# A change to a kernel

A Trainium2 kernel in Tile for eight cores. Each change is traced through the code before it is run; then its result is given, and at the end why.

## The inputs

From the reference program:

~~~python
D_MODEL = 1024
BATCH = 1
SEQ = 512
DEPTH = 2
CTX_LEN = 256
GRID_W = 64
N_MIXERS = 2
EXPAND = 2
D_INNER = EXPAND * D_MODEL
MLSTM_HEADS = 4
MLSTM_HEAD_DIM = D_INNER // MLSTM_HEADS
CHUNK = 64
CONV_K = 3
FOURIER_GROUPS = 8
FOURIER_GROUP_DIM = D_INNER // FOURIER_GROUPS
N_MLSTM_LAYERS = (DEPTH + 1) // 2
N_FOURIER_LAYERS = DEPTH // 2
LAST_MLSTM = ((DEPTH - 1) // N_MIXERS) * N_MIXERS
EPS = 1e-6
kernel_name = "mlstm_fourier_hybrid_dit_prefix"
H = MLSTM_HEADS
DH = MLSTM_HEAD_DIM
_drawn_inputs = setup_float32
def setup_float32(seed: int = 0) -> dict:
    key = jax.random.key(0)
    ks = jax.random.split(key, 24)
    nA, nB, E = N_MLSTM_LAYERS, N_FOURIER_LAYERS, D_INNER
    nrm = jax.random.normal
    return {
        "x": nrm(ks[0], (BATCH, SEQ, D_MODEL), jnp.float32),
        "c": nrm(ks[1], (BATCH, D_MODEL), jnp.float32),
        "ctx": nrm(ks[2], (BATCH, CTX_LEN, D_MODEL), jnp.float32),
        "c_ctx": nrm(ks[3], (D_MODEL,), jnp.float32),
        "norm_g": 1.0 + 0.1 * nrm(ks[4], (DEPTH, D_MODEL), jnp.float32),
        "w_ada": nrm(ks[5], (DEPTH, D_MODEL, 3 * D_MODEL), jnp.float32) * D_MODEL ** -0.5,
        "b_ada": 0.02 * nrm(ks[6], (DEPTH, 3 * D_MODEL), jnp.float32),
        "m_w_in": nrm(ks[7], (nA, D_MODEL, 3 * E), jnp.float32) * D_MODEL ** -0.5,
        "m_conv_w": nrm(ks[8], (nA, CONV_K, CONV_K, 1, E), jnp.float32) / CONV_K,
        "m_conv_b": 0.02 * nrm(ks[9], (nA, E), jnp.float32),
        "m_w_q": nrm(ks[10], (nA, H, DH, DH), jnp.float32) * DH ** -0.5,
        "m_w_k": nrm(ks[11], (nA, H, DH, DH), jnp.float32) * DH ** -0.5,
        "m_w_if": nrm(ks[12], (nA, 2, 3, E, 2 * H), jnp.float32) * (3 * E) ** -0.5,
        "m_b_i": 0.1 * nrm(ks[13], (nA, 2, H), jnp.float32),
        "m_b_f": jnp.linspace(3.0, 6.0, H, dtype=jnp.float32) + 0.1 * nrm(ks[14], (nA, 2, H), jnp.float32),
        "m_ln_w": 1.0 + 0.1 * nrm(ks[15], (nA, E), jnp.float32),
        "m_skip": 1.0 + 0.1 * nrm(ks[16], (nA, E), jnp.float32),
        "m_w_out": nrm(ks[17], (nA, E, D_MODEL), jnp.float32) * E ** -0.5,
        "f_w_in": nrm(ks[18], (nB, D_MODEL, 2 * E), jnp.float32) * D_MODEL ** -0.5,
        "f_w_out": nrm(ks[19], (nB, E, D_MODEL), jnp.float32) * E ** -0.5,
        "norm_f": 1.0 + 0.1 * nrm(ks[20], (D_MODEL,), jnp.float32),
    }
def setup_float32(seed=0):
    import zlib
    import numpy as np
    out = dict(_drawn_inputs(seed))
    spreads = {}
    factors = {'m_conv_b': 3.11, 'm_b_i': 25.484}
    for name, (base, spread) in spreads.items():
        noise = np.random.default_rng([zlib.crc32(name.encode()), seed]).standard_normal(out[name].shape)
        drawn = base * np.exp(spread * noise) if base else spread * noise
        out[name] = __import__('jax').numpy.asarray(drawn.astype(out[name].dtype))
    for name, factor in factors.items():
        out[name] = (out[name] * factor).astype(out[name].dtype)
    return out
def setup_inputs():
    return {k: jnp.asarray(v).astype(jnp.bfloat16) for k, v in setup_float32(0).items()}
~~~

## The kernel

This version passes the check below. Parts that the changes do not touch are left out, as marked.

~~~python
import numpy as np
from contextlib import ExitStack
from concourse import mybir
import concourse.bass as bass
from concourse.replica_groups import get_cc_xor_peer_info
BF = mybir.dt.bfloat16
F32 = mybir.dt.float32
ALU = mybir.AluOpType
ACT = mybir.ActivationFunctionType
AX = mybir.AxisListType
G = [list(range(8))]
ALL = ("core_a", "core_b", "hbm")
HEAD = ("core_a", "core_b")
EPS = 1e-6
def input_shard_spec():
    return {
        "w_ada": (None, None, ALL),
        "b_ada": (None, ALL),
        "m_conv_w": (None, None, None, None, HEAD),
        "m_conv_b": (None, HEAD),
        "m_w_q": (None, HEAD, None, None),
        "m_w_k": (None, HEAD, None, None),
        "m_w_if": (None, None, None, HEAD, None),
        "m_b_i": (None, None, HEAD),
        "m_b_f": (None, None, HEAD),
        "m_ln_w": (None, HEAD),
        "m_skip": (None, HEAD),
        "m_w_out": (None, HEAD, None),
# ... lines 29 to 46 left out
    ev = 2 * np.pi * np.outer(n, n) / 256.0
# ... lines 48 to 53 left out
    sel = np.zeros((2, 64, 2, 2, 129), np.float32)
    parc = np.zeros((2, 128, 4), np.float32)
# ... lines 56 to 60 left out
        for tt in range(2):
# ... lines 62 to 64 left out
def kernel(tc, ins, outs):
# ... lines 66 to 77 left out
    par = pid % 2
    hd = pid // 2
    hf = pid // 4
    out = outs[0]
    POOL = mybir.EngineType.Pool
    with ExitStack() as es:
        es.enter_context(tc.manual_schedule(engines={mybir.EngineType.PE, mybir.EngineType.DVE, mybir.EngineType.Activation}))
        sb = es.enter_context(tc.tile_pool(name="sb", bufs=1))
        pp = es.enter_context(tc.tile_pool(name="pp", bufs=8, space=bass.MemoryType.PSUM))
        def T(shape, dt, name, **kw):
            return sb.tile(shape, dt, name=name, **kw)
        def PS(shape, dt=F32, name="ps"):
            return pp.tile(shape, dt, name=name, tag="ps")
        mm = nc.tensor.matmul
        V, A, P, S = nc.vector, nc.scalar, nc.gpsimd, nc.sync
        def after_(x, y):
            tc.add_manual_dep(x.ins, y.ins.name, mybir.DependencyInfo(mybir.DependencyClass.Sync, mybir.DependencyReason.DATA), reason="")
        def ld(o, i, eng=None, after=None):
            r = (eng or S).dma_start(out=o, in_=i)
            if after is not None:
                after_(r, after)
            return r
        def gather(dst, src, **kw):
            with tc.collective(replica_groups=G, shared_outs=[dst], sems=1) as cc:
                inc = cc.remote_dma_broadcast_einops(dst, src, remote_sem=cc.sems[0], **kw)
                trig = cc.last_trigger
                cc.wait_inc(cc.sems[0], inc, acquire=[dst])
            return trig
        def swap(cc, sem, dst, src):
            inc = 0
            for arm in tc.SwitchCoreId([POOL], n=128):
                peer = get_cc_xor_peer_info(arm.logical, 1)
                inc = bin(peer.peer_dma_mask).count("1")
                cc.remote_dma_fused([bass.RemoteDMATransfer(
                    dma_engine_mask=peer.peer_dma_mask, srcs=[src],
                    dsts=[bass.Dst(dst, rid=peer.peer_routing_id, pnc=peer.peer_pid, write_sem=sem.sem)],
                    alu_op=bass.HOSTGEN_ALU_COPY)])
            return inc
# ... lines 116 to 130 left out
        idb = T([128, 128], BF, "idb")
# ... lines 132 to 134 left out
        parc = T([128, 4], F32, "parc")
# ... lines 136 to 141 left out
        w_in = ins["m_w_in"][0]
        wx = T([128, 8, 512], BF, "wx", tag="wx")
        wo = T([128, 8, 512], BF, "wo", tag="wo")
        wz = T([128, 8, 512], BF, "wz", tag="wz")
        def wx_load(h, after=None):
            ld(wx[:, 4 * h:4 * h + 4], w_in[512 * h:512 * h + 512, bass.ds(hd * 512, 512)].rearrange("(k p) c -> p k c", p=128), after=after)
        wx_load(0)
        ld(vecb[:, 0, 0:8], ins["norm_g"][0].rearrange("(k p) -> p k", p=128))
        ssg = [T([128, 2], F32, f"ss{i}") for i in range(2)]
        V.memset(ssg[1][:], 1.0)
        mhalf = T([128, 4], F32, "mhalf")
        V.memset(mhalf[:], -0.5)
# ... lines 154 to 157 left out
        onb = T([128, 128], BF, "onb")
# ... lines 159 to 161 left out
        acol = T([128, 2, 32], F32, "acol")
# ... lines 163 to 165 left out
        def rsq(ap, n):
            P.tensor_tensor(ap, ap, mhalf[0:ap.shape[0], 0:n], ALU.pow)
        def warm(n, l, rhs):
            wps = PS([128, 512], name="wps")
            for _ in range(n):
                mm(wps[:], l, rhs, start=True, stop=True)
# ... lines 172 to 181 left out
        cwf = T([128, 9, 4], F32, "cwf")
        diag = T([128, 9, 4, 128], BF, "diag", tag="d9")
        gsc = T([128, 8, 2], F32, "gsc")
        adaf = ada[:].rearrange("p r a b -> p (r a) b")
        def sq_v(i):
            n = np_[i]
            V.scalar_tensor_tensor(junk[0:n, 1, :], xn[0:n, i, :], 1.0, xn[0:n, i, :], ALU.mult, ALU.mult, accum_out=ssg[i // 2][0:n, i % 2:i % 2 + 1])
        def sq_a(i):
            A.activation(junk[:, 0, :], xn[:, i, :], ACT.Square, accum_out=ssg[i // 2][:, i % 2:i % 2 + 1])
        def rstd_x(g):
            V.tensor_scalar(ssg[g][:], ssg[g][:], 1.0 / 1024, EPS, ALU.mult, ALU.add)
            rsq(ssg[g][:], 2)
        def xhat(i):
            n = np_[i]
            V.tensor_scalar(xh[0:n, i, :], xn[0:n, i, :], ssg[i // 2][0:n, i % 2:i % 2 + 1], None, ALU.mult)
        def tr_x(i, k):
            n = np_[i]
            nc.tensor.transpose(hps[k // 2][:, k % 2, cof[i]:cof[i] + n], xh[0:n, i, 128 * k:128 * k + 128], idb[0:n, 0:n])
# ... lines 200 to 203 left out
        rstd_x(0)
        sq_v(2)
        sq_a(3)
        xhat(0)
        V.tensor_scalar(ssg[1][:], ssg[1][:], 1.0 / 1024, EPS, ALU.mult, ALU.add)
        rsq(ssg[1][:], 2)
        xhat(1)
        ps = PS([128, 3, 2])
        for t3 in range(3):
# ... lines 213 to 224 left out
        trig = gather(ada[:], ada_mine[:], repeat="R p a b -> S p R a b")
        V.tensor_copy(cwf[:], cw[:])
        V.tensor_copy(cvf[:], cvec[:])
        wx_load(1, after=trig)
        ld(vecb[:, 1, 0:8], ins["norm_g"][1].rearrange("(k p) -> p k", p=128), after=trig)
        ld(vecb[:, 1, 8:11], ins["b_ada"][1].rearrange("(k p) -> p k", p=128), after=trig)
        wif = T([128, 6, 4, 8], BF, "wif")
        ld(wif[:].rearrange("p a j g -> p a (j g)"), ins["m_w_if"][0].rearrange("r a (p j) g -> p (r a) (j g)", j=4), after=trig)
        bif = T([128, 2, 2], BF, "bif")
        ld(bif[:, 0, :], ins["m_b_i"][0].rearrange("r h -> (r h)").partition_broadcast(128), after=trig)
        ld(bif[:, 1, :], ins["m_b_f"][0].rearrange("r h -> (r h)").partition_broadcast(128), after=trig)
        wq = T([128, 4, 512], BF, "wq", tag="wq")
        wk = T([128, 4, 512], BF, "wk", tag="wk")
        ld(wk[:], ins["m_w_k"][0, 0].rearrange("(p j) e -> p j e", j=4), after=trig)
        ld(wq[:], ins["m_w_q"][0, 0].rearrange("(p j) e -> p j e", j=4), after=trig)
        for tap in range(6):
            V.tensor_scalar(diag[:, tap, 0, :], idb[:], cwf[:, tap, 0:1], None, ALU.mult)
        for j in (2, 3):
            for tap in range(9):
                dl = P.tensor_scalar(diag[:, tap, j, :], idb[:], cwf[:, tap, j:j + 1], None, ALU.mult)
# ... lines 245 to 248 left out
            V.scalar_tensor_tensor(gsc[:, :, b], adaf[:, 8:16, b], 1.0, vecb[:, 0, 0:8], ALU.add, ALU.mult)
        for k in range(8):
            ps = hps[k // 2][:, k % 2]
            if k in (0, 2, 3, 5, 7):
                V.tensor_scalar(hT[:, k, 0:320], ps[:, 0:320], gsc[:, k, 0:1], adaf[:, k, 0:1], ALU.mult, ALU.add)
                V.tensor_scalar(hT[:, k, 320:450], ps[:, 320:450], gsc[:, k, 1:2], adaf[:, k, 1:2], ALU.mult, ALU.add)
            else:
                A.activation(hT[:, k, 0:320], ps[:, 0:320], ACT.Identity, scale=gsc[:, k, 0:1], bias=adaf[:, k, 0:1])
                A.activation(hT[:, k, 320:450], ps[:, 320:450], ACT.Identity, scale=gsc[:, k, 1:2], bias=adaf[:, k, 1:2])
        for tap in range(6, 9):
            V.tensor_scalar(diag[:, tap, 0, :], idb[:], cwf[:, tap, 0:1], None, ALU.mult)
        g0c = T([128, 1], F32, "g0c")
        V.tensor_copy(g0c[:], adaf[:, bass.ds(16 + pid, 1), 0])
        gwdep = True
        gw = T([128, 3, 4, 4, 2, 2, 2], BF, "gw")
        for kind in range(3):
# ... lines 265 to 273 left out
        sel = T([64, 2, 2, 129], F32, "sel", tag="sel")
# ... lines 275 to 280 left out
        identf, upperf, lowerf, onesf, revf = (cf[:, 128 * i:128 * i + 128] for i in range(5))
# ... lines 282 to 286 left out
        qt = T([128, 4, 384], BF, "qt")
        ktp = T([128, 4, 384], BF, "ktp")
# ... lines 289 to 292 left out
        def dve_conv(ops):
            for o in ops:
                if o < 9:
                    src, dst, wc = xp[:, 1, o // 3:o // 3 + 4, o % 3:o % 3 + 64], al, cwf[:, o, 1:2]
                else:
                    src, dst, wc = cp[:, 1, o - 9:o + 119], acc[:, 256:384], cwf[:, o - 6, 1:2]
                if o in (0, 9):
                    V.tensor_scalar(dst, src, wc, None, ALU.mult)
                else:
                    V.scalar_tensor_tensor(dst, src, wc, dst, ALU.mult, ALU.add)
# ... lines 303 to 319 left out
        def xm_tile(j, i):
            o = 128 * i if i < 2 else 322
            return xmA[:, j, o:o + 128]
        dve_conv(range(5, 12))
        def conv(j):
            ps = PS([128, 384])
            for tap in range(9):
                dr, dc = tap // 3, tap % 3
                mm(ps[:, 0:256].rearrange("p (r c) -> p r c", c=64), diag[:, tap, j, :], xp[:, j, dr:dr + 4, dc:dc + 64], start=(tap == 0), stop=(tap == 8))
            for dc in range(3):
                mm(ps[:, 256:384], diag[:, 3 + dc, j, :], cp[:, j, dc:dc + 128], start=(dc == 0), stop=(dc == 2))
            A.activation(xc[:, j, :], ps[:], ACT.Silu, bias=cvf[:, 0, j:j + 1])
        conv(0)
        grec = T([128, 8, 12], F32, "grec")
# ... lines 334 to 344 left out
        conv(2)
        A.activation(xc[:, 1, :], acc[:], ACT.Silu, bias=cvf[:, 0, 1:2])
        conv(3)
        lnq = T([128, 2, 4], F32, "lnq")
        V.tensor_scalar(lnq[:, 0, :], cvf[:, 1, :], 0.25, None, ALU.mult)
        V.tensor_scalar(lnq[:, 1, :], cvf[:, 2, :], 0.5, None, ALU.mult)
        for w, dst in ((wk, kt), (wq, qt)):
# ... lines 352 to 354 left out
                    mm(kps[je][:], v[:, jd, :, je], xc[:, jd, :], start=(jd == 0), stop=(jd == 3))
            for je in range(4):
                sc_ = 512.0 ** -0.5 if dst is kt else 1.0
                if je % 2 == 0:
                    A.mul(dst[:, je, :], kps[je][:], sc_)
                else:
                    V.tensor_scalar(dst[:, je, :], kps[je][:], sc_, None, ALU.mult)
# ... lines 362 to 364 left out
        def ada1_mm():
            for t3 in range(3):
                for k in range(8):
                    mm(ada1p[:, t3:t3 + 1], wada[1][:, k, 128 * t3:128 * t3 + 128], csil[:, 0, k:k + 1], start=(k == 0), stop=(k == 7))
        gps = PS([128, 3, 32])
        n = 0
        for kind in (2, 1, 0):
            if kind == 0:
                ada1_mm()
            for j in range(4):
                for i in range(3):
                    l = xm_tile(j, i) if kind == 2 else (qt, kt)[kind][:, j, 128 * i:128 * i + 128]
                    mm(gps[:, i, :], l, gwf[:, kind, j, :], start=(n == 0), stop=(n == 35))
                    n += 1
        gsrc = T([128, 8, 3, 4], F32, "gsrc")
        V.tensor_copy(gsrc[:], gps[:].rearrange("p i (s c) -> p s i c", s=8))
        inc_g = cc.remote_dma_broadcast_einops(grec[:], gsrc[:].rearrange("p s i c -> p s (i c)"), remote_sem=cc.sems[2], rearrange="R p S c -> S p R c")
        trig2 = cc.last_trigger
        V.tensor_tensor(ada1m[:], ada1p[:], vecb[:, 1, 8:11], ALU.add)
        cc.remote_dma_broadcast_einops(ada1[:], ada1m[:], remote_sem=cc.sems[3], repeat="R p a -> S p R a")
        cc.wait_inc(cc.sems[2], inc_g, acquire=[grec[:]])
        cc.wait_inc(cc.sems[1], inc_k, acquire=[ktp[:]])
        cc.wait_inc(cc.sems[0], inc_v, acquire=[vtp[:]])
# ... lines 388 to 390 left out
        wu = T([128, 8, 256], BF, "wu", tag="wq")
# ... lines 392 to 395 left out
        xs = T([128, 4, 128], BF, "xs")
        ld(xs[:], ins["x"][0][:, bass.ds(pid * 128, 128)].rearrange("(i p) d -> p i d", p=128), after=trig2)
        wout = T([128, 4, 1024], BF, "wout", tag="wq2")
        ld(wout[:], ins["m_w_out"][0].rearrange("(p j) d -> p j d", j=4), after=trig2)
        seqm = T([128, 2, 2, 512], BF, "seqm")
# ... lines 401 to 411 left out
        def score(ps, ii, t, i):
            for j in range(4):
                mm(ps[:, ii, :], t[:, j, 128 * i:128 * i + 128], qt[:, j, 0:256], start=(j == 0), stop=(j == 3))
        scp = [PS([128, 2, 256]) for _ in range(2)]
        score(scp[0], 0, kt, 0)
        score(scp[0], 1, kt, 1)
        score(scp[1], 0, kt, 2)
        score(scp[1], 1, ktp, 2)
        zsb = T([128, 4, 256], BF, "zsb", tag="zsb")
        ttb = T([128, 2, 2, 256], BF, "ttb")
        g1t = T([128, 4, 256], BF, "g1t", tag="g1t")
        g2t = T([128, 4, 256], BF, "g2t", tag="g2t")
        def proj(w, j2, ps=None, lo=0, hi=16):
            v = w[:].rearrange("p k (q j) -> p k q j", j=4)
            if ps is None:
                ps = PS([128, 2, 256])
            for jj, k in [(a // 8, a % 8) for a in range(lo, hi)]:
                    mm(ps[:, jj, :], v[:, k, :, 2 * j2 + jj], hT[:, k, 0:256], start=(k == 0), stop=(k == 7))
            return ps
        gs = T([128, 2, 3, 2, 2], F32, "gs")
        V.tensor_reduce(gs[:].rearrange("q p i d t -> q p (i d t)"), grec[:].rearrange("q (h p) c -> q p c h", p=2), AX.X, ALU.add)
        gk = T([128, 2, 2, 6], F32, "gk")
        for t in (1, 0):
            for d in range(2):
                b3 = bif[:, t, d:d + 1]
                cs = gs[:, :, 2, d, t]
                ls = gs[:, :, 0:2, d, t]
                if d == 1:
                    cs, ls = cs[:, ::-1], ls[:, ::-1, ::-1]
                V.tensor_tensor(gk[:, t, d, 0:2], cs, b3.to_broadcast([128, 2]), ALU.add)
                V.tensor_tensor(gk[:, t, d, 2:6].rearrange("q (p i) -> q p i", i=2), ls, b3.unsqueeze(2).to_broadcast([128, 2, 2]), ALU.add)
        sp = spp[:, 1:13].rearrange("p (d k) -> p d k", d=2)
        A.activation(sp, gk[:, 1], ACT.Softplus, scale=-1.0)
        A.activation(dmy[:, 1:2], spp[:, 1:2], ACT.Exp)
# ... lines 446 to 450 left out
            mm(fps[:, d, :], upperf if d == 0 else lowerf, sp[:, d, :], start=(d == 0), stop=False)
        mm(fps[:].rearrange("p d k -> p (d k)"), onesf, px[:].rearrange("p d k -> p (d k)"), start=False, stop=True)
        V.tensor_tensor(acol[:, :, 0:6], gk[:, 0], fps[:], ALU.add)
        arow = PS([64, 128])
        mm(arow[0:32, :], acol[:, 0, :], identf, start=True, stop=True)
        mm(arow[32:64, :], acol[:, 1, :], revf, start=True, stop=True)
        A.copy(sT[:, 0:2], scp[1][:])
        sc3 = PS([128, 2, 256])
        score(sc3, 0, ktp, 0)
        fc = T([128, 2, 6], F32, "fc")
        V.tensor_copy(fc[:], fps[:])
        ac = T([128, 2, 6], F32, "ac")
        V.tensor_copy(ac[:, 0, 0:1], acol[:, 0, bass.ds(par, 1)])
        V.tensor_copy(ac[:, 0, 1:2], acol[:, 0, bass.ds(1 - par, 1)])
        V.tensor_scalar(ac[:, 0, 2:4], acol[:, 0, bass.ds(4 - 2 * par, 2)], parc[:, 2:3], None, ALU.add)
        sc = T([64, 128], F32, "sc")
        V.tensor_tensor_scan(sc[:], arow[:], zr[:], 0.0, ALU.max, ALU.max)
        dg = T([64, 64], F32, "dg")
        V.tensor_scalar(dg[:], identf[0:64, 0:64], sc[:, 127:128], None, ALU.mult)
        cps = PS([64, 64])
        mm(cps[:], blkf, dg[:], start=True, stop=True)
        score(sc3, 1, ktp, 1)
        zp0 = proj(wz, 0, None, 0, 3)
        A.copy(sT[:, 2:4], sc3[:])
        V.tensor_copy(ac[:, 0, 4:6], acol[:, 0, bass.ds(2 + 2 * par, 2)])
        V.tensor_copy(ac[:, 1, 0:1], acol[:, 1, bass.ds(1 - par, 1)])
        V.tensor_copy(ac[:, 1, 1:2], acol[:, 1, bass.ds(par, 1)])
        V.tensor_scalar(ac[:, 1, 2:4], acol[:, 1, bass.ds(2 + 2 * par, 2)][:, ::-1], parc[:, 3:4], None, ALU.add)
        V.tensor_copy(ac[:, 1, 4:6], acol[:, 1, bass.ds(4 - 2 * par, 2)][:, ::-1])
        car = T([64, 1], F32, "car")
        V.tensor_reduce(car[:], cps[:], AX.X, ALU.max)
        mrow = T([64, 128], F32, "mrow")
        V.tensor_scalar(mrow[:], sc[:], car[:], None, ALU.max)
        mrev = T([64, 128], F32, "mrev")
        V.tensor_copy(mrev[:], mrow[:, ::-1])
        mcp = PS([128, 2, 2])
        mbp = [0, 0]
        for d in range(2):
            src = mrow if d == 0 else mrev
# ... lines 490 to 497 left out
        sh1 = T([128, 8, 128], BF, "sh1", tag="sh1")
# ... lines 499 to 503 left out
        def weights(d):
            f = 1 + d
            for i in range(4):
                A.activation(wT_[:, d, i, :], mbp[d][:], ACT.Exp, bias=ac[:, d, i:i + 1])
                if i % 2 == 1:
                    V.tensor_tensor(pT[:, d, i - 1:i + 1], sT[:, i - 1:i + 1], wT_[:, d, i - 1:i + 1], ALU.mult)
            if d == 0:
                A.activation(wO[:, d, 0:2, :].rearrange("p u t -> p (u t)"), mbp[d][:], ACT.Exp, bias=ac[:, d, 4:5])
                A.activation(wO[:, d, 3, :], mbp[d][:, 128:256], ACT.Exp, bias=ac[:, d, 5:6])
            else:
                A.activation(wO[:, d, 2:4, :].rearrange("p u t -> p (u t)"), mbp[d][:], ACT.Exp, bias=ac[:, d, 5:6])
                A.activation(wO[:, d, 0, :], mbp[d][:, 0:128], ACT.Exp, bias=ac[:, d, 4:5])
            V.tensor_tensor(pO[:, d, f, :], sO[:, f, :], wO[:, d, f, :], ALU.mult)
            V.scalar_tensor_tensor(pO[:, d, 0::3, :], wO[:, d, 0::3, :], 1.0, sOm[:, d], ALU.min, ALU.mult)
        for d in range(2):
            src = mrow if d == 0 else mrev
            mm(mcp[:, d, :], src[:], sel[:, d, :, 128], start=True, stop=True)
        proj(wz, 0, zp0, 3, 16)
        zp1 = proj(wz, 1)
        weights(0)
        nv = T([128, 2, 2], F32, "nv")
        V.tensor_tensor(nv[:, 0, :], mcp[:, 0, :], fc[:, 0, bass.ds(2 + 2 * par, 2)], ALU.add)
        V.tensor_tensor(nv[:, 1, :], mcp[:, 1, :], fc[:, 1, bass.ds(4 - 2 * par, 2)][:, ::-1], ALU.add)
        def zev(j2, ps):
            js = slice(2 * j2, 2 * j2 + 2)
            A.activation(ttb[:, j2], ps[:], ACT.Tanh, scale=0.5)
            V.scalar_tensor_tensor(zsb[:, js, :], ttb[:, j2], 1.0, ps[:], ALU.add, ALU.mult)
        zl = T([128, 4, 256], BF, "zl")
        def oev_a(j2, ps):
            A.activation(ttb[:, j2], ps[:], ACT.Tanh, scale=0.5)
        def oev_v(j2):
            js = slice(2 * j2, 2 * j2 + 2)
            V.scalar_tensor_tensor(g1t[:, js, :], ttb[:, j2], 1.0, zl[:, js, :], ALU.add, ALU.mult)
        def g2(j):
            V.scalar_tensor_tensor(g2t[:, j, :], xc[:, j, 0:256], lnq[:, 1, j:j + 1], zsb[:, j, :], ALU.mult, ALU.mult)
        weights(1)
# ... lines 540 to 547 left out
        def wz2_scale(ks):
            for k in ks:
                A.activation(wz2[:, k, :], wzz[:, k, :], ACT.Copy, scale=gsc1[:, k:k + 1])
# ... lines 551 to 560 left out
        yt = [T([128, 4, 128], BF, f"yt{tt}") for tt in range(2)]
        def pv_mm(tt, d, dps):
            ps = PS([128, 512])
            ts = slice(128 * tt, 128 * tt + 128)
            ops = [(pT[:, d, 0, ts], vt[:, 2]), (pT[:, d, 1, ts], vtp[:, 2]), (pT[:, d, 2, ts], vtp[:, 0]), (pT[:, d, 3, ts], vtp[:, 1])]
            if (d, tt) in ((0, 1), (1, 0)):
                ops.append((pO[:, d, 1 + d, :], vt[:, d]))
            ops.append((pO[:, d, 3 * tt, :], vt[:, tt]))
            m = len(ops) - 1
            for n, (l, rr) in enumerate(ops):
                mm(dps[:, d:d + 1], l, ob[:], start=(n == 0), stop=(n == m))
                mm(ps[:], l, rr, start=(n == 0), stop=(n == m))
            return ps
        def den(tt, dps):
            rd = rden[tt][:]
            V.scalar_tensor_tensor(rd, dps[:], -1.0, clampv[:, :, tt], ALU.mult, ALU.max)
            V.tensor_tensor(rd, dps[:], rd, ALU.max)
            V.reciprocal(rd, rd)
        def norm1(tt, ps):
            V.scalar_tensor_tensor(hs[tt][:], ps[:], rden[tt][:, 1:2], hs[tt][:], ALU.mult, ALU.add)
            V.bn_stats(st[tt][:], hs[tt][:])
            V.bn_aggr(mv[tt][:], st[tt][:])
            V.tensor_scalar(mv[tt][:, 1:2], mv[tt][:, 1:2], EPS, None, ALU.add)
            rsq(mv[tt][:, 1:2], 1)
        def norm2(tt):
            V.tensor_scalar(hn[tt][:], hs[tt][:], mv[tt][:, 0:1], mv[tt][:, 1:2], ALU.subtract, ALU.mult)
        def wu2_scale(ks):
            for k in ks:
                V.tensor_scalar(wu2[:, k, :], wu[:, k, :], gsc1[:, k:k + 1], None, ALU.mult)
        def hnT(tt):
            ps = PS([128, 4, 128], BF)
            for j in range(4):
                nc.tensor.transpose(ps[:, j, :], hn[tt][:, 128 * j:128 * j + 128], idb[:])
            return ps
        def yt_ev(tt, ps):
            V.tensor_tensor(yt[tt][:], ps[:], g1t[:, :, 128 * tt:128 * tt + 128], ALU.mult)
            V.tensor_tensor(yt[tt][:], yt[tt][:], g2t[:, :, 128 * tt:128 * tt + 128], ALU.add)
        dps = [0, 0]
        dps[0] = PS([128, 2])
        pv00 = pv_mm(0, 0, dps[0])
        pv01 = pv_mm(0, 1, dps[0])
        dps[1] = PS([128, 2])
        pv10 = pv_mm(1, 0, dps[1])
        pv11 = pv_mm(1, 1, dps[1])
        op0 = proj(wo, 0)
        op1 = proj(wo, 1)
        g2(0)
        g2(1)
        den(0, dps[0])
# ... lines 610 to 613 left out
        den(1, dps[1])
        A.activation(hs[1][:], pv10[:], ACT.Copy, scale=rden[1][:, 0:1])
        norm2(0)
        norm1(1, pv11)
        oev_a(0, op0)
        oev_v(0)
        norm2(1)
        oev_a(1, op1)
        xsT = T([128, 4, 128], F32, "xsT", tag="wqk")
        psx = PS([128, 4, 128], BF)
        for i in range(4):
            nc.tensor.transpose(psx[:, i, :], xs[:, i, :], idb[:])
        shu = T([128, 256], F32, "shu")
        g1b = T([128, 512], BF, "g1b")
        shz = T([128, 2], F32, "shz")
        wzv = wzz[:].rearrange("p k (q j) -> p k q j", j=2)
        hT0 = hnT(0)
        psh = PS([128, 256])
        for k in range(8):
            mm(psh[:], sh1[:, k, :], wu[:, k, :], start=(k == 0), stop=(k == 7))
        hT1 = hnT(1)
        psg = PS([128, 512])
        for k in range(4):
            mm(psg[:, 128 * k:128 * k + 128], onb[:], dg1[:, k, :], start=True, stop=True)
        oev_v(1)
        yt_ev(0, hT0)
        yt_ev(1, hT1)
        A.copy(xsT[:], psx[:])
        A.copy(shu[:], psh[:])
        A.copy(g1b[:], psg[:])
        yps = [T([128, 8, 128], BF, f"yps{tt}", tag=f"yps{tt}") for tt in range(2)]
        yr = [T([128, 8, 128], BF, f"yr{tt}", tag=f"yr{tt}") for tt in range(2)]
        def w_out(tt):
            for hh in range(2):
                ps = PS([128, 512])
                for j in range(4):
                    mm(ps[:], yt[tt][:, j, :], wout[:, j, 512 * hh:512 * hh + 512], start=(j == 0), stop=(j == 3))
                dst = yps[tt][:, 4 * hh:4 * hh + 4, :].rearrange("p s c -> p (s c)")
                if hh == 0:
                    A.copy(dst, ps[:])
                else:
                    V.tensor_copy(dst, ps[:])
        def wf_scale(i, h):
            w = wf[i][:].rearrange("p r j d -> p (r j) d")[:, 4 * h:4 * h + 4]
            V.tensor_tensor(w, w, g1b[:].unsqueeze(1).to_broadcast([128, 4, 512]), ALU.mult)
# ... lines 659 to 664 left out
        cc = ycc.__enter__()
        w_out(0)
        inc = cc.remote_dma_broadcast_einops(yr[0][:], yps[0][:], remote_sem=cc.sems[0], rearrange="R p S c -> S p R c")
        wf_scale(0, 0)
        w_out(1)
        cc.remote_dma_broadcast_einops(yr[1][:], yps[1][:], remote_sem=cc.sems[1], rearrange="R p S c -> S p R c")
        wz2_scale(range(4))
        wu2_scale(range(8))
        psz_ = PS([128, 2])
        for j in range(2):
            for k in range(8):
                mm(psz_[:, j:j + 1], wzv[:, k, :, j], sh1[:, k, 0:1], start=(k == 0), stop=(k == 7))
        for tt in range(2):
            cc.wait_inc(cc.sems[tt], inc, acquire=[yr[tt][:]])
        def x1_sum(tt):
            ps = PS([128, 256])
            for u in range(2):
                for h in range(4):
                    mm(ps[:, 128 * u:128 * u + 128], yr[tt][:, 2 * h + u, :], idb[:], start=(h == 0), stop=(h == 3))
            V.scalar_tensor_tensor(x1s[tt][:].rearrange("p (u t) -> p u t", u=2), ps[:].rearrange("p (u t) -> p u t", u=2), g0c[:], xsT[:].rearrange("p (u w) t -> p w u t", u=2)[:, tt], ALU.mult, ALU.add)
            cc.remote_dma_broadcast_einops(x1a[:, tt], x1s[tt][:], remote_sem=cc.sems[2 + 2 * tt], repeat="R p c -> S p R c")
            A.activation(sq[:, tt], x1s[tt][:], ACT.Square)
        def x1_sq(tt):
            ssp = PS([128, 2])
            for u in range(2):
                mm(ssp[:, u:u + 1], sq[:, tt, 128 * u:128 * u + 128], ob[:], start=True, stop=True)
            V.tensor_copy(x1q[tt][:], ssp[:])
            cc.remote_dma_broadcast_einops(ssa[:, tt], x1q[tt][:], remote_sem=cc.sems[3 + 2 * tt], repeat="R p c -> S p R c")
        x1_sum(0)
        x1_sum(1)
        V.tensor_copy(shz[:], psz_[:])
        x1_sq(0)
        x1_sq(1)
        A.activation(dmy[:, 2:3], sq[:, 1, 0:1], ACT.Silu)
        wz2_scale(range(4, 8))
        warm(2, idb[:], seqm[:, 0, 0, :])
        for tt in range(2):
            cc.wait_inc(cc.sems[2 + 2 * tt], 16, acquire=[x1a[:, tt]])
            cc.wait_inc(cc.sems[3 + 2 * tt], 16, acquire=[ssa[:, tt]])
# ... lines 704 to 706 left out
        r1 = [T([128, 2], F32, f"r1{tt}") for tt in range(2)]
        un = T([128, 2, 2, 256], BF, "un", tag="g2t")
        upm = T([128, 2, 2, 256], BF, "upm")
        zact = T([128, 2, 2, 2, 128], BF, "zact")
        rb = T([128, 2, 2, 128], F32, "rb")
        dgr = T([128, 2, 2, 128], F32, "dgr", tag="sel")
        ztb = T([128, 4, 256], F32, "ztb", tag="wT_")
        wz2v = wz2[:].rearrange("p k (q j) -> p k q j", j=2)
        psu, psz, rps = [0, 0], [0, 0], [0, 0]
        def r_chain(tt):
            V.tensor_reduce(r1[tt][:], ssa[:, tt].rearrange("p r u -> p u r"), AX.X, ALU.add)
            V.tensor_scalar(r1[tt][:], r1[tt][:], 1.0 / 1024, EPS, ALU.mult, ALU.add)
            rsq(r1[tt][:], 2)
        def r_diag(tt):
            for u in range(2):
                V.tensor_scalar(dgr[:, tt, u, :], identf, r1[tt][:, u:u + 1], None, ALU.mult)
        def u_mm(tt):
            psu[tt] = PS([128, 2, 256])
            for u in range(2):
                for k in range(8):
                    mm(psu[tt][:, u, :], x1a[:, tt, k, 128 * u:128 * u + 128], wu2[:, k, :], start=(k == 0), stop=(k == 7))
        def u_ev(tt):
            for u in range(2):
                V.scalar_tensor_tensor(un[:, tt, u, :], psu[tt][:, u, :], r1[tt][:, u:u + 1], shu[:], ALU.mult, ALU.add)
            V.tensor_tensor(upm[:, 0, tt, :], un[:, tt, 0, :], un[:, tt, 1, :], ALU.add)
            V.tensor_tensor(upm[:, 1, tt, :], un[:, tt, 0, :], un[:, tt, 1, :], ALU.subtract)
        def z_mm(tt, j):
            if j == 0:
                psz[tt] = PS([128, 2, 256])
            for k in range(8):
                mm(psz[tt][:, j, :], wz2v[:, k, :, j], x1a[:, tt, k, 0:256], start=(k == 0), stop=(k == 7))
        def r_mm(tt):
            rps[tt] = PS([128, 2, 128])
            for u in range(2):
                mm(rps[tt][:, u, :], onesf, dgr[:, tt, u, :], start=True, stop=True)
            A.copy(rb[:, tt], rps[tt][:])
        def z_ev(tt, js=(0, 1)):
            for j in js:
                zt = ztb[:, 2 * tt + j].rearrange("p (u t) -> p u t", u=2)
                V.tensor_tensor(zt, psz[tt][:, j, :].rearrange("p (u t) -> p u t", u=2), rb[:, tt], ALU.mult)
                A.activation(zact[:, j, :, tt, :], zt, ACT.Silu, bias=shz[:, j:j + 1])
# ... lines 748 to 811 left out
        fall = [T([128, 8, 256], BF, f"fall{i}", tag=("hT", "wT_")[i]) for i in range(2)]
        ob4 = [[T([128, 2, 2, 256], BF, f"ob4{i}{q}", tag=("wO", "pO", "yps0", "yps1")[2 * i + q]) for q in range(2)] for i in range(2)]
# ... lines 814 to 824 left out
        rf = T([128, 4], F32, "rf")
        V.tensor_reduce(rf[:], sfa[:].rearrange("p (h q) i -> p q h i", h=2), AX.XY, ALU.add)
        A.activation(rf[:], rf[:], ACT.Sqrt, scale=1.0 / 1024, bias=epst[:])
        V.reciprocal(rf[:], rf[:])
        for i in range(2):
            for q in range(4):
                fv, ov = fall[i][:, q::4, :], ob4[i][q // 2][:, q % 2]
                if q != 3:
                    V.tensor_scalar(ov, fv, rf[:, q:q + 1], None, ALU.mult)
                else:
                    A.activation(ov, fv, ACT.Copy, scale=rf[:, q:q + 1])
        ov = out[0].rearrange("(q t) (h i c) -> i q t h c", t=128, i=2, c=256)
        for i in range(2):
            for b in range(2):
                for h in range(2):
                    ld(ov[i, 2 * b:2 * b + 2, :, h, :].rearrange("q t c -> t q c"), ob4[i][b][:, :, h, :], (S, A)[h])
~~~

## The check

Each version is built for the chip and then run in the instruction-level simulator with its race detector on. The run must end, and the outputs must be finite and agree with the reference within bounds. A version can fail by a data race, a semaphore race, a deadlock, NaN or inf, wrong values, a read of memory that it has not written, or a refusal by the build. The simulator fills memory that was never written with NaN and refuses most reads of bytes that still belong to an earlier tile. Tile gives a tile its slot at its first write; tiles of one tag take their slots in the order in which the code first writes them, while other ready work may be reordered; a deadlock over slots is found when the kernel is built.

## Change 1, to the kernel above

~~~diff
--- before.py
+++ after.py
@@ -21,8 +21,6 @@
         "m_w_q": (None, HEAD, None, None),
         "m_w_k": (None, HEAD, None, None),
         "m_w_if": (None, None, None, HEAD, None),
-        "m_b_i": (None, None, HEAD),
-        "m_b_f": (None, None, HEAD),
         "m_ln_w": (None, HEAD),
         "m_skip": (None, HEAD),
         "m_w_out": (None, HEAD, None),
@@ -230,15 +228,13 @@
         ld(vecb[:, 1, 8:11], ins["b_ada"][1].rearrange("(k p) -> p k", p=128), after=trig)
         wif = T([128, 6, 4, 8], BF, "wif")
         ld(wif[:].rearrange("p a j g -> p a (j g)"), ins["m_w_if"][0].rearrange("r a (p j) g -> p (r a) (j g)", j=4), after=trig)
-        bif = T([128, 2, 2], BF, "bif")
-        ld(bif[:, 0, :], ins["m_b_i"][0].rearrange("r h -> (r h)").partition_broadcast(128), after=trig)
-        ld(bif[:, 1, :], ins["m_b_f"][0].rearrange("r h -> (r h)").partition_broadcast(128), after=trig)
+        bif = T([128, 2, 2, 4], BF, "bif")
+        ld(bif[:, 0].rearrange("p r h -> p (r h)"), ins["m_b_i"][0].rearrange("r h -> (r h)").partition_broadcast(128), after=trig)
+        ld(bif[:, 1].rearrange("p r h -> p (r h)"), ins["m_b_f"][0].rearrange("r h -> (r h)").partition_broadcast(128), after=trig)
         wq = T([128, 4, 512], BF, "wq", tag="wq")
         wk = T([128, 4, 512], BF, "wk", tag="wk")
         ld(wk[:], ins["m_w_k"][0, 0].rearrange("(p j) e -> p j e", j=4), after=trig)
         ld(wq[:], ins["m_w_q"][0, 0].rearrange("(p j) e -> p j e", j=4), after=trig)
-        for tap in range(6):
-            V.tensor_scalar(diag[:, tap, 0, :], idb[:], cwf[:, tap, 0:1], None, ALU.mult)
         for j in (2, 3):
             for tap in range(9):
                 dl = P.tensor_scalar(diag[:, tap, j, :], idb[:], cwf[:, tap, j:j + 1], None, ALU.mult)
@@ -255,7 +251,7 @@
             else:
                 A.activation(hT[:, k, 0:320], ps[:, 0:320], ACT.Identity, scale=gsc[:, k, 0:1], bias=adaf[:, k, 0:1])
                 A.activation(hT[:, k, 320:450], ps[:, 320:450], ACT.Identity, scale=gsc[:, k, 1:2], bias=adaf[:, k, 1:2])
-        for tap in range(6, 9):
+        for tap in range(9):
             V.tensor_scalar(diag[:, tap, 0, :], idb[:], cwf[:, tap, 0:1], None, ALU.mult)
         g0c = T([128, 1], F32, "g0c")
         V.tensor_copy(g0c[:], adaf[:, bass.ds(16 + pid, 1), 0])
@@ -345,6 +341,9 @@
         conv(2)
         A.activation(xc[:, 1, :], acc[:], ACT.Silu, bias=cvf[:, 0, 1:2])
         conv(3)
+        bsc = T([128, 8, 4], F32, "bsc")
+        for u in range(2):
+            V.tensor_scalar(bsc[:].rearrange("p (h u) (d t) -> p u t d h", u=2, d=2)[:, u], bif[:], 0.25, None, ALU.mult)
         lnq = T([128, 2, 4], F32, "lnq")
         V.tensor_scalar(lnq[:, 0, :], cvf[:, 1, :], 0.25, None, ALU.mult)
         V.tensor_scalar(lnq[:, 1, :], cvf[:, 2, :], 0.5, None, ALU.mult)
@@ -355,7 +354,7 @@
                     mm(kps[je][:], v[:, jd, :, je], xc[:, jd, :], start=(jd == 0), stop=(jd == 3))
             for je in range(4):
                 sc_ = 512.0 ** -0.5 if dst is kt else 1.0
-                if je % 2 == 0:
+                if je % 2 == (dst is qt):
                     A.mul(dst[:, je, :], kps[je][:], sc_)
                 else:
                     V.tensor_scalar(dst[:, je, :], kps[je][:], sc_, None, ALU.mult)
@@ -369,15 +368,14 @@
         gps = PS([128, 3, 32])
         n = 0
         for kind in (2, 1, 0):
-            if kind == 0:
-                ada1_mm()
             for j in range(4):
                 for i in range(3):
                     l = xm_tile(j, i) if kind == 2 else (qt, kt)[kind][:, j, 128 * i:128 * i + 128]
                     mm(gps[:, i, :], l, gwf[:, kind, j, :], start=(n == 0), stop=(n == 35))
                     n += 1
+        ada1_mm()
         gsrc = T([128, 8, 3, 4], F32, "gsrc")
-        V.tensor_copy(gsrc[:], gps[:].rearrange("p i (s c) -> p s i c", s=8))
+        V.tensor_tensor(gsrc[:], gps[:].rearrange("p i (s c) -> p s i c", s=8), bsc[:].unsqueeze(2).to_broadcast([128, 8, 3, 4]), ALU.add)
         inc_g = cc.remote_dma_broadcast_einops(grec[:], gsrc[:].rearrange("p s i c -> p s (i c)"), remote_sem=cc.sems[2], rearrange="R p S c -> S p R c")
         trig2 = cc.last_trigger
         V.tensor_tensor(ada1m[:], ada1p[:], vecb[:, 1, 8:11], ALU.add)
@@ -428,18 +426,14 @@
             for jj, k in [(a // 8, a % 8) for a in range(lo, hi)]:
                     mm(ps[:, jj, :], v[:, k, :, 2 * j2 + jj], hT[:, k, 0:256], start=(k == 0), stop=(k == 7))
             return ps
-        gs = T([128, 2, 3, 2, 2], F32, "gs")
-        V.tensor_reduce(gs[:].rearrange("q p i d t -> q p (i d t)"), grec[:].rearrange("q (h p) c -> q p c h", p=2), AX.X, ALU.add)
         gk = T([128, 2, 2, 6], F32, "gk")
-        for t in (1, 0):
-            for d in range(2):
-                b3 = bif[:, t, d:d + 1]
-                cs = gs[:, :, 2, d, t]
-                ls = gs[:, :, 0:2, d, t]
-                if d == 1:
-                    cs, ls = cs[:, ::-1], ls[:, ::-1, ::-1]
-                V.tensor_tensor(gk[:, t, d, 0:2], cs, b3.to_broadcast([128, 2]), ALU.add)
-                V.tensor_tensor(gk[:, t, d, 2:6].rearrange("q (p i) -> q p i", i=2), ls, b3.unsqueeze(2).to_broadcast([128, 2, 2]), ALU.add)
+        gv = grec[:].rearrange("q (h p) (i d t) -> q d t p i h", p=2, d=2, t=2)
+        for d in range(2):
+            cs, ls = gv[:, d, :, :, 2], gv[:, d, :, :, 0:2]
+            if d == 1:
+                cs, ls = cs[:, :, ::-1], ls[:, :, ::-1, ::-1]
+            V.tensor_reduce(gk[:, :, d, 0:2], cs, AX.X, ALU.add)
+            V.tensor_reduce(gk[:, :, d, 2:6].rearrange("q t (p i) -> q t p i", i=2), ls, AX.X, ALU.add)
         sp = spp[:, 1:13].rearrange("p (d k) -> p d k", d=2)
         A.activation(sp, gk[:, 1], ACT.Softplus, scale=-1.0)
         A.activation(dmy[:, 1:2], spp[:, 1:2], ACT.Exp)
@@ -451,18 +445,19 @@
             mm(fps[:, d, :], upperf if d == 0 else lowerf, sp[:, d, :], start=(d == 0), stop=False)
         mm(fps[:].rearrange("p d k -> p (d k)"), onesf, px[:].rearrange("p d k -> p (d k)"), start=False, stop=True)
         V.tensor_tensor(acol[:, :, 0:6], gk[:, 0], fps[:], ALU.add)
+        zp0 = proj(wz, 0, None, 0, 3)
         arow = PS([64, 128])
         mm(arow[0:32, :], acol[:, 0, :], identf, start=True, stop=True)
         mm(arow[32:64, :], acol[:, 1, :], revf, start=True, stop=True)
         A.copy(sT[:, 0:2], scp[1][:])
         sc3 = PS([128, 2, 256])
         score(sc3, 0, ktp, 0)
+        proj(wz, 0, zp0, 3, 6)
         fc = T([128, 2, 6], F32, "fc")
         V.tensor_copy(fc[:], fps[:])
         ac = T([128, 2, 6], F32, "ac")
         V.tensor_copy(ac[:, 0, 0:1], acol[:, 0, bass.ds(par, 1)])
         V.tensor_copy(ac[:, 0, 1:2], acol[:, 0, bass.ds(1 - par, 1)])
-        V.tensor_scalar(ac[:, 0, 2:4], acol[:, 0, bass.ds(4 - 2 * par, 2)], parc[:, 2:3], None, ALU.add)
         sc = T([64, 128], F32, "sc")
         V.tensor_tensor_scan(sc[:], arow[:], zr[:], 0.0, ALU.max, ALU.max)
         dg = T([64, 64], F32, "dg")
@@ -470,19 +465,19 @@
         cps = PS([64, 64])
         mm(cps[:], blkf, dg[:], start=True, stop=True)
         score(sc3, 1, ktp, 1)
-        zp0 = proj(wz, 0, None, 0, 3)
         A.copy(sT[:, 2:4], sc3[:])
-        V.tensor_copy(ac[:, 0, 4:6], acol[:, 0, bass.ds(2 + 2 * par, 2)])
-        V.tensor_copy(ac[:, 1, 0:1], acol[:, 1, bass.ds(1 - par, 1)])
-        V.tensor_copy(ac[:, 1, 1:2], acol[:, 1, bass.ds(par, 1)])
-        V.tensor_scalar(ac[:, 1, 2:4], acol[:, 1, bass.ds(2 + 2 * par, 2)][:, ::-1], parc[:, 3:4], None, ALU.add)
-        V.tensor_copy(ac[:, 1, 4:6], acol[:, 1, bass.ds(4 - 2 * par, 2)][:, ::-1])
         car = T([64, 1], F32, "car")
         V.tensor_reduce(car[:], cps[:], AX.X, ALU.max)
         mrow = T([64, 128], F32, "mrow")
         V.tensor_scalar(mrow[:], sc[:], car[:], None, ALU.max)
         mrev = T([64, 128], F32, "mrev")
         V.tensor_copy(mrev[:], mrow[:, ::-1])
+        V.tensor_copy(ac[:, 0, 4:6], acol[:, 0, bass.ds(2 + 2 * par, 2)])
+        V.tensor_scalar(ac[:, 0, 2:4], acol[:, 0, bass.ds(4 - 2 * par, 2)], parc[:, 2:3], None, ALU.add)
+        V.tensor_copy(ac[:, 1, 0:1], acol[:, 1, bass.ds(1 - par, 1)])
+        V.tensor_copy(ac[:, 1, 1:2], acol[:, 1, bass.ds(par, 1)])
+        V.tensor_scalar(ac[:, 1, 2:4], acol[:, 1, bass.ds(2 + 2 * par, 2)][:, ::-1], parc[:, 3:4], None, ALU.add)
+        V.tensor_copy(ac[:, 1, 4:6], acol[:, 1, bass.ds(4 - 2 * par, 2)][:, ::-1])
         mcp = PS([128, 2, 2])
         mbp = [0, 0]
         for d in range(2):
@@ -518,7 +513,7 @@
         for d in range(2):
             src = mrow if d == 0 else mrev
             mm(mcp[:, d, :], src[:], sel[:, d, :, 128], start=True, stop=True)
-        proj(wz, 0, zp0, 3, 16)
+        proj(wz, 0, zp0, 6, 16)
         zp1 = proj(wz, 1)
         weights(0)
         nv = T([128, 2, 2], F32, "nv")
@@ -531,9 +526,9 @@
         zl = T([128, 4, 256], BF, "zl")
         def oev_a(j2, ps):
             A.activation(ttb[:, j2], ps[:], ACT.Tanh, scale=0.5)
-        def oev_v(j2):
-            js = slice(2 * j2, 2 * j2 + 2)
-            V.scalar_tensor_tensor(g1t[:, js, :], ttb[:, j2], 1.0, zl[:, js, :], ALU.add, ALU.mult)
+        hz = [T([128, 4, 128], BF, f"hz{tt}") for tt in range(2)]
+        def hz_ev(tt, ps):
+            V.tensor_tensor(hz[tt][:], ps[:], zl[:, :, 128 * tt:128 * tt + 128], ALU.mult)
         def g2(j):
             V.scalar_tensor_tensor(g2t[:, j, :], xc[:, j, 0:256], lnq[:, 1, j:j + 1], zsb[:, j, :], ALU.mult, ALU.mult)
         weights(1)
@@ -592,9 +587,10 @@
             for j in range(4):
                 nc.tensor.transpose(ps[:, j, :], hn[tt][:, 128 * j:128 * j + 128], idb[:])
             return ps
-        def yt_ev(tt, ps):
-            V.tensor_tensor(yt[tt][:], ps[:], g1t[:, :, 128 * tt:128 * tt + 128], ALU.mult)
-            V.tensor_tensor(yt[tt][:], yt[tt][:], g2t[:, :, 128 * tt:128 * tt + 128], ALU.add)
+        def yt_ev(tt, j2):
+            js, ts = slice(2 * j2, 2 * j2 + 2), slice(128 * tt, 128 * tt + 128)
+            V.scalar_tensor_tensor(hz[tt][:, js], ttb[:, j2, :, ts], 1.0, hz[tt][:, js], ALU.add, ALU.mult)
+            V.tensor_tensor(yt[tt][:, js], hz[tt][:, js], g2t[:, js, ts], ALU.add)
         dps = [0, 0]
         dps[0] = PS([128, 2])
         pv00 = pv_mm(0, 0, dps[0])
@@ -603,6 +599,10 @@
         pv10 = pv_mm(1, 0, dps[1])
         pv11 = pv_mm(1, 1, dps[1])
         op0 = proj(wo, 0)
+        psx = PS([128, 4, 128], BF)
+        for i in range(4):
+            nc.tensor.transpose(psx[:, i, :], xs[:, i, :], idb[:])
+        hT0 = hnT(0)
         op1 = proj(wo, 1)
         g2(0)
         g2(1)
@@ -616,18 +616,15 @@
         norm2(0)
         norm1(1, pv11)
         oev_a(0, op0)
-        oev_v(0)
+        hz_ev(0, hT0)
+        yt_ev(0, 0)
         norm2(1)
         oev_a(1, op1)
         xsT = T([128, 4, 128], F32, "xsT", tag="wqk")
-        psx = PS([128, 4, 128], BF)
-        for i in range(4):
-            nc.tensor.transpose(psx[:, i, :], xs[:, i, :], idb[:])
         shu = T([128, 256], F32, "shu")
         g1b = T([128, 512], BF, "g1b")
         shz = T([128, 2], F32, "shz")
         wzv = wzz[:].rearrange("p k (q j) -> p k q j", j=2)
-        hT0 = hnT(0)
         psh = PS([128, 256])
         for k in range(8):
             mm(psh[:], sh1[:, k, :], wu[:, k, :], start=(k == 0), stop=(k == 7))
@@ -635,24 +632,22 @@
         psg = PS([128, 512])
         for k in range(4):
             mm(psg[:, 128 * k:128 * k + 128], onb[:], dg1[:, k, :], start=True, stop=True)
-        oev_v(1)
-        yt_ev(0, hT0)
-        yt_ev(1, hT1)
+        yt_ev(0, 1)
+        hz_ev(1, hT1)
+        yt_ev(1, 0)
+        yt_ev(1, 1)
+        wu2_scale(range(8))
         A.copy(xsT[:], psx[:])
         A.copy(shu[:], psh[:])
         A.copy(g1b[:], psg[:])
         yps = [T([128, 8, 128], BF, f"yps{tt}", tag=f"yps{tt}") for tt in range(2)]
         yr = [T([128, 8, 128], BF, f"yr{tt}", tag=f"yr{tt}") for tt in range(2)]
         def w_out(tt):
-            for hh in range(2):
-                ps = PS([128, 512])
+            for lo, n, ev in ((0, 512, A.copy), (512, 256, V.tensor_copy), (768, 256, A.copy)):
+                ps = PS([128, n])
                 for j in range(4):
-                    mm(ps[:], yt[tt][:, j, :], wout[:, j, 512 * hh:512 * hh + 512], start=(j == 0), stop=(j == 3))
-                dst = yps[tt][:, 4 * hh:4 * hh + 4, :].rearrange("p s c -> p (s c)")
-                if hh == 0:
-                    A.copy(dst, ps[:])
-                else:
-                    V.tensor_copy(dst, ps[:])
+                    mm(ps[:], yt[tt][:, j, :], wout[:, j, lo:lo + n], start=(j == 0), stop=(j == 3))
+                ev(yps[tt][:].rearrange("p s c -> p (s c)")[:, lo:lo + n], ps[:])
         def wf_scale(i, h):
             w = wf[i][:].rearrange("p r j d -> p (r j) d")[:, 4 * h:4 * h + 4]
             V.tensor_tensor(w, w, g1b[:].unsqueeze(1).to_broadcast([128, 4, 512]), ALU.mult)
@@ -669,7 +664,6 @@
         w_out(1)
         cc.remote_dma_broadcast_einops(yr[1][:], yps[1][:], remote_sem=cc.sems[1], rearrange="R p S c -> S p R c")
         wz2_scale(range(4))
-        wu2_scale(range(8))
         psz_ = PS([128, 2])
         for j in range(2):
             for k in range(8):
@@ -709,7 +703,7 @@
         upm = T([128, 2, 2, 256], BF, "upm")
         zact = T([128, 2, 2, 2, 128], BF, "zact")
         rb = T([128, 2, 2, 128], F32, "rb")
-        dgr = T([128, 2, 2, 128], F32, "dgr", tag="sel")
+        dgr = T([128, 2, 2, 128], BF, "dgr", tag="sel")
         ztb = T([128, 4, 256], F32, "ztb", tag="wT_")
         wz2v = wz2[:].rearrange("p k (q j) -> p k q j", j=2)
         psu, psz, rps = [0, 0], [0, 0], [0, 0]
@@ -719,7 +713,7 @@
             rsq(r1[tt][:], 2)
         def r_diag(tt):
             for u in range(2):
-                V.tensor_scalar(dgr[:, tt, u, :], identf, r1[tt][:, u:u + 1], None, ALU.mult)
+                V.tensor_scalar(dgr[:, tt, u, :], idb[:], r1[tt][:, u:u + 1], None, ALU.mult)
         def u_mm(tt):
             psu[tt] = PS([128, 2, 256])
             for u in range(2):
@@ -738,7 +732,7 @@
         def r_mm(tt):
             rps[tt] = PS([128, 2, 128])
             for u in range(2):
-                mm(rps[tt][:, u, :], onesf, dgr[:, tt, u, :], start=True, stop=True)
+                mm(rps[tt][:, u, :], onb[:], dgr[:, tt, u, :], start=True, stop=True)
             A.copy(rb[:, tt], rps[tt][:])
         def z_ev(tt, js=(0, 1)):
             for j in js:
@@ -826,15 +820,14 @@
         V.tensor_reduce(rf[:], sfa[:].rearrange("p (h q) i -> p q h i", h=2), AX.XY, ALU.add)
         A.activation(rf[:], rf[:], ACT.Sqrt, scale=1.0 / 1024, bias=epst[:])
         V.reciprocal(rf[:], rf[:])
+        ov = out[0].rearrange("(q t) (h i c) -> i q t h c", t=128, i=2, c=256)
+        for i in range(2):
+            for q in (0, 3, 1, 2):
+                fv, o = fall[i][:, q::4, :], ob4[i][q // 2][:, q % 2]
+                if q != 3:
+                    V.tensor_scalar(o, fv, rf[:, q:q + 1], None, ALU.mult)
+                else:
+                    A.activation(o, fv, ACT.Copy, scale=rf[:, q:q + 1])
         for i in range(2):
             for q in range(4):
-                fv, ov = fall[i][:, q::4, :], ob4[i][q // 2][:, q % 2]
-                if q != 3:
-                    V.tensor_scalar(ov, fv, rf[:, q:q + 1], None, ALU.mult)
-                else:
-                    A.activation(ov, fv, ACT.Copy, scale=rf[:, q:q + 1])
-        ov = out[0].rearrange("(q t) (h i c) -> i q t h c", t=128, i=2, c=256)
-        for i in range(2):
-            for b in range(2):
-                for h in range(2):
-                    ld(ov[i, 2 * b:2 * b + 2, :, h, :].rearrange("q t c -> t q c"), ob4[i][b][:, :, h, :], (S, A)[h])
+                ld(ov[i, q], ob4[i][q // 2][:, q % 2], A if q == 3 else S)
~~~

### Trace

1. Hunks in order.
 - Spec: `m_b_i`, `m_b_f` no longer sharded; each core gets all heads.
 - `bif` becomes [128,2,2,4], loads reshaped; diag taps 0..5 of j=0 join taps 6..8 after the `hT` loop.
 - New `bsc` [128,8,4] F32 from `bif`.
 - k/q evacuation swaps engines for q.
 - `ada1_mm()` moves after the gate matmuls; `gsrc` becomes gps + bsc.
 - `gs` goes; `gk` is reduced straight from `grec`.
 - `zp0` starts before `arow`, in pieces 0-3, 3-6, 6-16; the `ac` writes move.
 - `oev_v` goes; new `hz[tt]`, `hz_ev`, and `yt_ev(tt, j2)`.
 - `psx` and `hT0 = hnT(0)` move to between `op0` and `op1`.
 - `hz_ev`/`yt_ev` calls are placed; `wu2_scale` moves up; `w_out` is three pieces of 512, 256, 256.
 - `dgr` becomes BF, with `idb` and `onb`.
 - Output scaling order and one store per (i,q).

2. Is the bias counted once? Before, `gs` summed 4 heads, then added the bias. Now `bsc[:, s]` for s = 2h+u holds 0.25·bias of head h, in columns (d t). `(h u) (d t) -> p u t d h` taken at u gives [128, t, d, h] = [128,2,2,4], the shape of `bif` (t = i/f, r = direction, h). The receiver sums 4 source cores per parity: 4·0.25 = 1. Every i slot receives the term through `unsqueeze(2)`, and `hd = pid // 2` matches s//2. The value is the same.

3. Does the spec agree with the reads? Full `m_b_i[0]` is [2,4], so `r h -> (r h)` is 8 elements, and `bif[:, 0]` flattened is 8. Both loads precede the `bsc` op in the code, so the read carries a dependency on them.

4. `gk`: `gv` is q d t p i h. For d=0, `gv[:, 0, :, :, 2]` is q t p h, reduced over h (AX.X) to [128,2,2], equal to `gk[:, :, 0, 0:2]`. `ls` is q t p i h, reduced to q t p i, matching the output view. For d=1, cs reverses p and ls reverses p and i, as the old `cs[:, ::-1], ls[:, ::-1, ::-1]` did. The input has four free dims (t, p, i, h), and the Trainium skill's SBUF page describes an operand as a 4-D layout of step/count pairs. It fits.

5. `ada1_mm` after `gps`: the read `V.tensor_tensor(ada1m[:], ada1p[:], ...)` still follows it in code. `gps` keeps one start at n=0 and stop at n=35; other regions of its bank find clear bits and overwrite. `ada1p` is allocated in unprinted lines; its accumulation commands are the same. The `gsrc` operands are one PSUM (`gps`) and one SBUF (`bsc`), which VectorE may read.

6. Diag: `diag[:, tap, 0, :]` for nine taps is written after the `hT` loop and before `conv(0)`, whose matmuls read it. Nine writes, nine reads.

7. `zp0`: piece 0-3 is jj=0, k=0..2; 3-6 is k=3..5; 6-16 is k=6,7, then jj=1, k=0..7. Start occurs at k=0 only, and jj=1 starts after jj=0 stopped in the shared bank, so no partial sum is lost. The matmuls in between (`arow`, `sc3`, `cps`, `mbp`, `mcp`) write other tiles, each padded to a bank. `zp0` is now held earlier than `arow`, but the old order also held it beside `mcp`. `ac` is complete before `weights(0)` reads `ac[:, d, i:i + 1]`.

8. PSUM slots at the pv stage: `dps[0]`, pv00, pv01, `dps[1]`, pv10, pv11, op0 are 7 and `psx` makes 8. `hT0` needs a ninth, so a slot must come back from an earlier tile. `den(0, dps[0])` on VectorE releases `dps[0]` without needing any of `psx`, `hT0`, `op1`, so space alone does not close a cycle. The next question is what `hT0` reads.

9. Who writes `hn[0]` before `hnT(0)`? The reader is `nc.tensor.transpose(ps[:, j, :], hn[tt][:, 128 * j:128 * j + 128], idb[:])`, four instructions with tt=0, columns 0..127 up to 384..511. The call now stands right after the `psx` transposes and before `op1 = proj(wo, 1)`. The writer is `V.tensor_scalar(hn[tt][:], hs[tt][:], mv[tt][:, 0:1], mv[tt][:, 1:2], ALU.subtract, ALU.mult)` inside `norm2`. `def norm2` emits nothing; the emitting call is `norm2(0)`, which comes after `op1`, `g2(0)`, `g2(1)`, `den(0, ...)`, `den(1, ...)` and the `hs[1]` activation.

10. Could Tile still make the transpose wait for that write? Dependencies are recorded as each instruction is traced: a read depends on writes already recorded. At the four transposes no `norm2(0)` write exists; when it is traced, the edge between the two is write-after-read, so `norm2(0)` must wait for the transposes. The order is the reverse of what the value needs. PE is under `manual_schedule`, so its order follows the code too. In the old kernel `hT0 = hnT(0)` stood after `norm2(0)`, `norm1(1, pv11)` and `norm2(1)`, which supplied the edge.

11. Could an unprinted line write `hn[0]` earlier? The declaration of `hn` lies in left-out lines. Its content is the normalised `hs[0]`, which needs the `pv00` and `pv01` results and `den(0, dps[0])`; `den(0, ...)` is itself traced after the moved transposes. So no earlier line can hold the right values. With an ordinary declaration the tile has no write at all at that point, hence not even a slot, since Tile assigns one at the first write. The transposes read bytes nobody has written, or bytes of whichever tile last held that place.

12. Remaining places, briefly. `hT1 = hnT(1)` still follows `norm2(1)`. `hz_ev(0, hT0)` has one PSUM input, and `zl` is the tile `oev_v` read before. `yt_ev(0, 0)` reads `ttb[:, 0]` after `oev_a(0, op0)`; `yt_ev(0, 1)` follows `oev_a(1, op1)`. Shapes there are [128,2,128] throughout. `w_out` covers 0-512, 512-768, 768-1024, all 1024 columns.

13. `wu2_scale` reads `wu` and `gsc1`, written in unprinted lines above; `wu` was already read by `psh`. `dgr` in bf16 rounds the rstd by at most about 0.4%, beside bf16 data; both matmul operands are bf16. Output: `ov[i, q]` is [128,2,256], as is `ob4[i][q // 2][:, q % 2]`, and q in (0,3,1,2) covers all four before the stores.

14. Weighing: the moved `hT0 = hnT(0)` reads `hn[0]` with no write before it, on every schedule and every core. The other hunks close. A refusal or slot deadlock by the builder is a possible other face of the same fault, and wrong values or NaN would follow if the read were let through. The forecast is a read of memory not yet written, met at the transposes of `hn[0]`.

Verdict before the run: it reads memory that it has not written, or goes out of bounds (chance of passing: 4 in 100).

### Result

The version produced NaN or inf.

~~~text
concourse.bass_interp.WorkerFailure: Worker process crashed during simulation: 1 (exit code 1), 2 (exit code 1), 3 (exit code 1), 4 (exit code 1), 5 (exit code 1), 6 (exit code 1), 7 (exit code 1), 8 (exit code 1)
Worker 1 raised bass_rust.NonfiniteError: ps_1144 has 65536 nan elements, 100%
(The other workers' errors are in this exception's `raised`, and on stderr.)
~~~

## Trying a fix

Steps 9 and 10 found this fault. The 65536 nan elements, 100% of `ps_1144`, match 128·4·128, the whole tile that `hnT(0)` fills from unwritten `hn[0]`. The repair must trace these transposes after `norm2(0)` and before `hz_ev(0, hT0)`; `psx` can stay early.

~~~diff
--- before.py
+++ after.py
@@ -603,5 +603,4 @@
         for i in range(4):
             nc.tensor.transpose(psx[:, i, :], xs[:, i, :], idb[:])
-        hT0 = hnT(0)
         op1 = proj(wo, 1)
         g2(0)
@@ -615,4 +614,5 @@
         A.activation(hs[1][:], pv10[:], ACT.Copy, scale=rden[1][:, 0:1])
         norm2(0)
+        hT0 = hnT(0)
         norm1(1, pv11)
         oev_a(0, op0)
~~~

The transposes now carry a read-after-write edge on `norm2(0)`. For PSUM, `op1` is the ninth tile and takes a slot that `den(0, dps[0])` frees; `hT0` is the tenth and can follow `pv00` or `dps[1]`, whose readers need no later TensorE work. Remaining risks are the unprinted writes of `zl`, likely before `hz_ev(0, hT0)`, and the bf16 rounding of `dgr`. Both look small, so a pass is likely. Chance of passing: 88 in 100.

The patched version was refused by the build.

~~~text
(TensorScalarPtr: I-966)Source Kernel "test_kernel:timed_kernel"File "kernel.py",line 479 [INTERNAL_ERROR] [NCC_IBIR243] Access pattern out of bounds. Pattern: [[64,128],[-1,2]] - Please open a support ticket at https:/issues/new. You may also be able to obtain more information using the 'XLA_IR_DEBUG' and 'XLA_HLO_DEBUG' environment variables.
~~~

### A second try, on top of the first

The NaN message no longer appears. This refusal names line 479, a line the first patch left alone, so a second fault now shows. Counting from the hunk that starts at 465, line 479 is `V.tensor_scalar(ac[:, 1, 2:4], acol[:, 1, bass.ds(2 + 2 * par, 2)][:, ::-1], ...)`. `[64,128]` is `acol`'s 2·32 row over 128 partitions; `[-1,2]` is the reversed pair. The real elements, 35 + 2·par and 34 + 2·par, are inside the row. Likely the builder checked a start whose offset sits in the register: from 0, step -1 reaches -1. The same text passed before, so the change's move of the `ac` writes behind `mrev` is the likely trigger. A repair can keep register-placed reads forward and put the reversal on fixed addresses. The `ac[:, 1, 4:6]` and `nv[:, 1, :]` lines share the form.

~~~diff
--- before.py
+++ after.py
@@ -477,6 +477,6 @@
         V.tensor_copy(ac[:, 1, 0:1], acol[:, 1, bass.ds(1 - par, 1)])
         V.tensor_copy(ac[:, 1, 1:2], acol[:, 1, bass.ds(par, 1)])
-        V.tensor_scalar(ac[:, 1, 2:4], acol[:, 1, bass.ds(2 + 2 * par, 2)][:, ::-1], parc[:, 3:4], None, ALU.add)
-        V.tensor_copy(ac[:, 1, 4:6], acol[:, 1, bass.ds(4 - 2 * par, 2)][:, ::-1])
+        V.tensor_scalar(ac[:, 1, 2:4][:, ::-1], acol[:, 1, bass.ds(2 + 2 * par, 2)], parc[:, 3:4], None, ALU.add)
+        V.tensor_copy(ac[:, 1, 4:6][:, ::-1], acol[:, 1, bass.ds(4 - 2 * par, 2)])
         mcp = PS([128, 2, 2])
         mbp = [0, 0]
@@ -519,5 +519,5 @@
         nv = T([128, 2, 2], F32, "nv")
         V.tensor_tensor(nv[:, 0, :], mcp[:, 0, :], fc[:, 0, bass.ds(2 + 2 * par, 2)], ALU.add)
-        V.tensor_tensor(nv[:, 1, :], mcp[:, 1, :], fc[:, 1, bass.ds(4 - 2 * par, 2)][:, ::-1], ALU.add)
+        V.tensor_tensor(nv[:, 1][:, ::-1], mcp[:, 1][:, ::-1], fc[:, 1, bass.ds(4 - 2 * par, 2)], ALU.add)
         def zev(j2, ps):
             js = slice(2 * j2, 2 * j2 + 2)
~~~

Each pair keeps its values: reversing the destination, and `mcp` with it, gives what reversing the register-placed source gave. The fixed starts 9, 11 and 3 with step -1 stay inside their rows, and the dynamic reads now run forward as the accepted `ac[:, 0, 4:6]` copy does. The new risk is a backward write, a form not printed elsewhere, or another refusal behind this one. Instruction counts, tiles and edges stay the same, so a pass is the likelier outcome. Chance of passing: 80 in 100.

The patched version passed the check.

The run confirms both repairs together: `hnT(0)` after `norm2(0)`, and forward reads at register-placed starts; it was not run on a chip. The first repair removes the fault that change 1 met and gives up the early place of `hT0` before `op1`. The second changes no value: the elements of the refused read lie inside the row of `acol`, so the same work is only written in a form that the build accepts. The second try's trigger is unproven: "so the change's move of the `ac` writes" fits poorly, since the failing version held that move and reached the simulator. The `ac[:, 1, 4:6]` and `nv` edits were not tested alone.

## Why change 1 failed

Dependencies follow accesses in the order in which they are traced, as step 10 has it, and a later write gains only a wait on the earlier read. Before the change the place of `hnT(0)` behind `norm2(0)` gave the right order.

The second fault did not stop change 1 itself. Its message names an access pattern out of bounds; which start the build checked is inferred. Reversing a slice whose start depends on `par` gave a pattern that it refused; with the reversal on fixed addresses the build accepted the same values. Why the unchanged form was accepted in the kernel above, and in the version of change 1 that reached the simulator, is not shown.

A chip would be harmed by the first fault: the code makes `hz_ev(0, hT0)` consume whatever the bytes of `hn[0]` held, so `yt[0]` and the output would be wrong (not run).

The trace in hindsight. The forecast had the failure and its cause right, but its verdict named a read of unwritten memory, where the check reported NaN. Steps 9 and 10 decided it, and they hold. Recounted: four transposes over columns 0 to 511, and nine PSUM tiles up to `hT0`; both hold. Step 6's "nine reads" is a miscount: `conv(0)` reads `diag` in twelve matmuls, nine taps for `xp` and taps 3 to 5 again for `cp`; its conclusion, that the writes come first, stands. Step 11 rested on left-out lines for the declaration of `hn`, and step 8 on no left-out line holding another use of `dps[0]`. The first try rested on such lines too: the reader of `pv00` is not printed. Step 14 foresaw wrong values or NaN as another face of the fault, which is what showed; the run reached the simulator, so no slot deadlock stopped it. Step 14's "The other hunks close" was too wide: the moved `ac` lines were weighed in step 7 for their order only, not for the reversed slices at register-placed starts, and the first try met a refusal there. The patched version passed with the changes to the biases, `gk` and `dgr` kept, so what the other steps concluded of those is borne out by the check.

To carry over. When a helper call is hoisted, whether or not its engine is manually scheduled, find the call that emits the write of each tile it reads, not the `def`, and check that it is traced earlier; a later write only gains a wait on the early read. Where a slice starts at a register value, a reversed read of it can be refused by the build, though it was also accepted here; reading it forward and reversing the operands whose addresses are fixed gives the same values.
